# A change to a kernel

A Trainium2 kernel in raw Bass. Each change is traced through the code before it is run; then its result is given, and at the end why.

## The inputs

From the reference program:

~~~python
D_MODEL = 2048
BATCH = 1
SEQ = 512
DEPTH = 1
DEC_BATCH = 8
DEC_SEQ = 1
PAST_LEN = 4096
PAGE_SIZE = 128
MIX_WIDTH = D_MODEL
W_LRU = MIX_WIDTH // 2
LRU_HEADS = 8
LRU_HD = W_LRU // LRU_HEADS
CONV_W = 4
LRU_C = 8.0
W_POOL = MIX_WIDTH - W_LRU
POOL_WINDOWS = (2, 4, 8, 16)
POOL_GROUPS = len(POOL_WINDOWS)
POOL_GD = W_POOL // POOL_GROUPS
POOL_BUF = max(POOL_WINDOWS) - 1
D_FF = 4 * D_MODEL
EPS = 1e-6
kernel_name = "hymba_rglru_pool_decode_step"
_drawn_inputs = setup_inputs
def setup_inputs(seed: int = 0) -> dict:
    key = jax.random.key(seed)
    ks = jax.random.split(key, 24)
    f32 = jnp.float32
    nrm = lambda k, s, sc: jax.random.normal(k, s, f32) * sc
    a0 = jax.random.uniform(ks[10], (DEPTH, W_LRU), f32, 0.9, 0.999)
    base = a0 ** (1.0 / LRU_C)
    lru_lambda = jnp.log(base) - jnp.log1p(-base)
    return {
        "x_prompt": nrm(ks[0], (BATCH, SEQ, D_MODEL), 1.0),
        "x_sample": nrm(ks[1], (DEC_BATCH, DEC_SEQ, D_MODEL), 1.0),
        "state_lru_h": nrm(ks[2], (DEPTH, DEC_BATCH, W_LRU), 0.5),
        "state_conv": nrm(ks[3], (DEPTH, DEC_BATCH, CONV_W - 1, W_LRU), 1.0),
        "state_pool": nrm(ks[4], (DEPTH, DEC_BATCH, POOL_BUF, W_POOL), 1.0),
        "norm_mix_g": 1.0 + nrm(ks[5], (DEPTH, D_MODEL), 0.02),
        "w_in": nrm(ks[6], (DEPTH, D_MODEL, 2 * W_LRU + W_POOL), D_MODEL ** -0.5),
        "conv_w": nrm(ks[7], (DEPTH, CONV_W, W_LRU), CONV_W ** -0.5),
        "conv_b": nrm(ks[8], (DEPTH, W_LRU), 0.01),
        "w_rg_a": nrm(ks[9], (DEPTH, LRU_HEADS, LRU_HD, LRU_HD), LRU_HD ** -0.5),
        "b_rg_a": nrm(ks[11], (DEPTH, W_LRU), 0.01),
        "w_rg_x": nrm(ks[12], (DEPTH, LRU_HEADS, LRU_HD, LRU_HD), LRU_HD ** -0.5),
        "b_rg_x": nrm(ks[13], (DEPTH, W_LRU), 0.01),
        "lru_lambda": lru_lambda,
        "w_pool": nrm(ks[14], (DEPTH, POOL_GROUPS, POOL_GD, POOL_GD), POOL_GD ** -0.5),
        "pool_scale": 0.5 + nrm(ks[15], (DEPTH, W_POOL), 0.05),
        "w_out": nrm(ks[16], (DEPTH, MIX_WIDTH, D_MODEL), MIX_WIDTH ** -0.5),
        "norm_mlp_g": 1.0 + nrm(ks[17], (DEPTH, D_MODEL), 0.02),
        "w_up": nrm(ks[18], (DEPTH, D_MODEL, D_FF), D_MODEL ** -0.5),
        "w_down": nrm(ks[19], (DEPTH, D_FF, D_MODEL), D_FF ** -0.5),
        "norm_final_g": 1.0 + nrm(ks[20], (D_MODEL,), 0.02),
    }
def setup_inputs(seed=0):
    import zlib
    import numpy as np
    out = dict(_drawn_inputs(seed))
    spreads = {}
    factors = {'b_rg_a': 23.486, 'b_rg_x': 8.0, 'norm_mlp_g': 3.25, 'norm_final_g': 8.248}
    for name, (base, spread) in spreads.items():
        noise = np.random.default_rng([zlib.crc32(name.encode()), seed]).standard_normal(out[name].shape)
        drawn = base * np.exp(spread * noise) if base else spread * noise
        out[name] = __import__('jax').numpy.asarray(drawn.astype(out[name].dtype))
    for name, factor in factors.items():
        out[name] = (out[name] * factor).astype(out[name].dtype)
    return out
~~~

## The kernel

This version passes the check below. Parts that the changes do not touch are left out, as marked.

~~~python
from contextlib import ExitStack
import concourse.bass as bass
from concourse import mybir
F32 = mybir.dt.float32
F32R = mybir.dt.float32r
ALU = mybir.AluOpType
ACT = mybir.ActivationFunctionType
AX_X = mybir.AxisListType.X
P = 128
D = 2048
KC = D // P
PROMPT = 512
SAMPLES = 8
TOK = PROMPT + SAMPLES
HALF = TOK // 2
W_LRU = 1024
HEADS = W_LRU // P
CONV_W = 4
WINDOWS = (2, 4, 8, 16)
POOL_BUF = 15
GROUPS = 4
EPS = 1e-6
UNIT = 2 * 256
RING = 4
PAIR_UNITS = 8
IN_PAIRS, OUT_PAIRS = 12, 8
HALF_COLS = PROMPT // 2
FF = 8192
KP = KC // 2
UP_PAIRS = FF // 256
DOWN_KP = FF // 256
PRODUCTS, FORMS = 7, 7
SLOTS, D_RING, WINDOW = 3, 3, 8
A11, S3, A12, A22, S1, S2, S4 = range(FORMS)
PRODUCT_FORM = (A11, S1, A12, S3, S4, S2, A22)
BANK_A, BANK_C, BANK_B, BANK_D = range(4)
PRODUCT_BANK = (BANK_A, BANK_B, BANK_A, BANK_C, BANK_B, BANK_D, BANK_C)
PRODUCT_OPENS = (True, True, False, True, False, True, False)
SEGMENTS = [(n, 0, n) for n in range(1, OUT_PAIRS)]
SEGMENTS += [(0, 0, KP // 2), (0, KP // 2, KP)]
SEGMENTS += [(n, 8 * g + n, min(8 * g + n + 8, DOWN_KP)) for g in range(4) for n in range(OUT_PAIRS) if g + n]
D_UNITS = [(seg, kp) for seg, (_, first, end) in enumerate(SEGMENTS) for kp in range(first, end)]
FIRST_USE, LAST_USE = {}, {}
for _u, (_seg, _kp) in enumerate(D_UNITS):
    FIRST_USE.setdefault(_kp, _u)
    LAST_USE[_kp] = _u
SEG_END = {_seg: _u for _u, (_seg, _) in enumerate(D_UNITS)}
FIRST_SEG = {_n: min(_s for _s, _x in enumerate(SEGMENTS) if _x[0] == _n) for _n in range(OUT_PAIRS)}
X2_SEG = len(SEGMENTS) - 3 * OUT_PAIRS
LAST_SEG = len(SEGMENTS) - OUT_PAIRS
def down_buf(seg):
    return seg % 2
def turn_at(kp):
    return max(FIRST_USE[kp] - 4, D_RING - 1 + kp)
H_HIGH_AT, H_LOW_AT, WORK_AT, Y_HIGH_AT, Y_LOW_AT = (n * KC * TOK * 4 for n in range(5))
W_AT = 5 * KC * TOK * 4
AUX_AT = W_AT + 3 * RING * UNIT * 4
LAST_AT = AUX_AT + 3 * UNIT * 4
ARENA = LAST_AT + (1 + SAMPLES + 3 + SAMPLES + POOL_BUF + SAMPLES) * HEADS * 4
FORM_SET = FORMS * HALF * 4
PAIR_BYTES = 2 * TOK * 4
STAGE_AT = 6 * 2 * FORM_SET
FREE_Y = 2 * FORM_SET
SQRT_2_OVER_PI = 0.7978845608028654
GELU_CUBIC = 0.044715
EXT = 3 + TOK + CONV_W * SAMPLES + 1
EXT_S = 3 + TOK
CONV = EXT_S + CONV_W * (SAMPLES - 1) + 1
PEXT = POOL_BUF + TOK + (POOL_BUF + 1) * SAMPLES
PEXT_S = POOL_BUF + TOK
ROWS_OF = {}
_at = 0
for _name, _n in (("g_mix", KC), ("g_mlp", KC), ("g_final", KC), ("conv_w", CONV_W * HEADS), ("conv_b", HEADS),
                  ("b_a", HEADS), ("b_x", HEADS), ("lam", HEADS), ("pool_scale", HEADS)):
    ROWS_OF[_name] = _at
    _at += _n
VECTORS = _at
ST_LRU, ST_CONV = 0, SAMPLES * HEADS
ST_POOL = ST_CONV + SAMPLES * 3 * HEADS
ST_COLS = ST_POOL + SAMPLES * POOL_BUF * HEADS
class Order:
    def __init__(self, eng, sem):
        self.eng, self.sem, self.count, self.shift = eng, sem, 0, 0
    def mark(self, ins):
        ins.then_inc(self.sem, 1)
        self.count += 1
    def settle(self):
        self.eng.wait_ge(self.sem, self.shift + self.count)
    def enter(self, turn, per_turn):
        self.saved, self.base, self.per_turn = self.shift, self.count, per_turn
        self.shift = self.shift + turn * per_turn
    def leave(self, turns):
        assert self.count - self.base == self.per_turn, (self.count - self.base, self.per_turn)
        self.shift, self.count = self.saved, self.base + turns * self.per_turn
def build(nc, x_prompt, x_sample, state_lru_h, state_conv, state_pool, norm_mix_g, w_in, conv_w, conv_b,
# ... lines 96 to 98 left out
    with ExitStack() as ctx:
        def sb(name, shape, dt=F32):
            return ctx.enter_context(nc.sbuf_tensor(name, shape, dt))
        def sem(name):
            return ctx.enter_context(nc.semaphore(name))
        sb("arena", [P, ARENA // 4])
        arena_at = nc.sbuf_base - ARENA
        def at_byte(name, offset, shape, dt=F32):
            return nc.alloc_sbuf_tensor_at(name, shape, dt, offset=arena_at + offset)
        h_high = at_byte("h_high", H_HIGH_AT, [P, KC, TOK], F32R)
        h_low = at_byte("h_low", H_LOW_AT, [P, KC, TOK], F32R)
# ... lines 110 to 120 left out
        pool_last = at_byte("pool_last", LAST_AT + (4 + 2 * SAMPLES) * HEADS * 4, [P, POOL_BUF + SAMPLES, HEADS])
        x2 = [at_byte(f"x2_{b}", STAGE_AT + b * PAIR_BYTES, [P, 2, TOK]) for b in range(2)]
        blocks = at_byte("blocks", STAGE_AT + 2 * PAIR_BYTES, [P, 4, HALF])
        sums = at_byte("sums", AUX_AT + 2 * UNIT * 4, [P, 3, HALF])
        sets = [at_byte(f"forms{o}", o * 2 * FORM_SET, [P, 2, FORMS, HALF], F32R) for o in range(6)]
        late_high, late_low = (at_byte(f"forms67_{part}", at, [P, 2, FORMS, HALF], F32R)
                               for part, at in (("high", Y_HIGH_AT), ("low", Y_LOW_AT)))
        s_high = [v[:, 0] for v in sets] + [late_high[:, n] for n in range(2)]
        s_low = [v[:, 1] for v in sets] + [late_low[:, n] for n in range(2)]
        even_rows = [at_byte(f"even_rows{b}", at, [P, KP, 256])
                     for b, at in enumerate((Y_HIGH_AT + FREE_Y, W_AT))]
        odd_rows = [at_byte(f"odd_rows{b}", at + KP * 256 * 4, [P, KP, 256])
                    for b, at in enumerate((Y_HIGH_AT + FREE_Y, W_AT))]
        t_sum = at_byte("t_sum", AUX_AT, [P, KP, P])
        slot_at = (Y_LOW_AT + FREE_Y, Y_LOW_AT + FREE_Y + 2 * KP * P * 4, W_AT + 2 * KP * 256 * 4)
        u_high = [at_byte(f"u_high{b}", at, [P, KP, P], F32R) for b, at in enumerate(slot_at)]
        u_low = [at_byte(f"u_low{b}", at + KP * P * 4, [P, KP, P], F32R) for b, at in enumerate(slot_at)]
        parts = at_byte("product_parts", STAGE_AT + 2 * PAIR_BYTES, [P, 4, HALF])
        p1_copy, p5_copy, p57, u2 = (parts[:, n] for n in range(4))
        f_out = [at_byte(f"f_out{b}", STAGE_AT + b * PAIR_BYTES, [P, 4, HALF]) for b in range(2)]
        d_raw = at_byte("d_raw", Y_HIGH_AT + FREE_Y, [P, D_RING, UNIT])
        d_high = at_byte("d_high", Y_HIGH_AT + FREE_Y + D_RING * UNIT * 4, [P, D_RING, 2, 256], F32R)
        d_low = at_byte("d_low", Y_HIGH_AT + FREE_Y + 2 * D_RING * UNIT * 4, [P, D_RING, 2, 256], F32R)
        window_at = [W_AT] + [b * 2 * PAIR_BYTES for b in range(WINDOW - 1)]
        f_high = [at_byte(f"f_high{b}", at, [P, 2, TOK], F32R) for b, at in enumerate(window_at)]
        f_low = [at_byte(f"f_low{b}", at + PAIR_BYTES, [P, 2, TOK], F32R) for b, at in enumerate(window_at)]
        x2_back = [at_byte(f"x2_back{b}", STAGE_AT + b * PAIR_BYTES, [P, 2, TOK]) for b in range(2)]
        resid = at_byte("resid", Y_LOW_AT, [P, KC, TOK])
        rstd = sb("rstd", [P, TOK])
        scratch = sb("scratch", [P, 4, TOK])
        ident = sb("ident", [P, P])
        ones = sb("ones", [P, P])
        vec = sb("vec", [P, P])
        half_bias = sb("half_bias", [P, 2 * HEADS])
        lru_c = sb("lru_c", [P, 2, HEADS])
        tiny = sb("tiny", [P, 4, HEADS])
        xs_t = sb("xs_t", [P, P])
        xs_rows = sb("xs_rows", [P, P])
        inv_count = sb("inv_count", [P, POOL_BUF])
        sumsq = sb("sumsq", [P, 5])
        sq_parts = sb("sq_parts", [P, 4, 4])
        sel = sb("sel", [P, SAMPLES])
        r_final = sb("r_final", [P, 4, 5])
        ps = ctx.enter_context(nc.psum_tensor("ps", [P, 8, 512], F32))
        flat = area[:].rearrange("p k t -> p (k t)")
        x_rows = flat[:, 0:4 * D].rearrange("p (t d) -> p t d", t=4)
        STATE_CHUNKS = 3 + SAMPLES
        state_rows = flat[:, 0:STATE_CHUNKS * P].rearrange("p (n f) -> p n f", n=STATE_CHUNKS)
        at = [0]
        def work(cols):
            at[0] += 2 * cols
            return flat[:, at[0] - 2 * cols:at[0]].rearrange("p (h t) -> p h t", h=2)
        conv_in = work(EXT)
        q = flat[:, 0:2 * TOK].rearrange("p (h t) -> p h t", h=2)
# ... lines 175 to 181 left out
        pooled, head_fix = work(TOK), work(POOL_BUF)
        y_rows = resid[:, :, 0:PROMPT]
        sample_squares = aux_raw[:].rearrange("p (a t) -> p a t", a=4)
        samples_y, samples_out = xs_rows, xs_t
        x_t_dram = nc.dram_tensor("x_t_spill", (KC, P, PROMPT), F32).ap()
        x2_dram = nc.dram_tensor("x2_spill", (OUT_PAIRS, P, 2, TOK), F32).ap()
        f_dram = nc.dram_tensor("f_spill", (DOWN_KP, P, 2, TOK), F32).ap()
# ... lines 189 to 210 left out
        lru_y, y_hi, y_lo = sem("lru_y"), sem("y_hi"), sem("y_lo")
        pooled_ready, pooled_hi, pooled_lo, pool_mm = (sem("pooled_ready"), sem("pooled_hi"), sem("pooled_lo"),
                                                       sem("pool_mm"))
        last_ready, last_t, last_copied = sem("last_ready"), sem("last_t"), sem("last_copied")
        x_back = [sem(f"x_back{b}") for b in range(2)]
        x2_out = [sem(f"x2_out{b}") for b in range(2)]
        pair_evac = sem("pair_evac")
        blocks_ready, sums_ready, out_sq, sq_summed = sem("blocks_ready"), sem("sums_ready"), sem("out_sq"), sem("sq_summed")
        s_hi, s_lo = sem("s_hi"), sem("s_lo")
        rows_in = [[sem(f"{which}_rows_in{b}") for b in range(2)] for which in ("even", "odd")]
        t_ready = {r: sem(f"t_ready{r}") for r in (1, 3, 5, 6)}
        u_hi, u_lo, u_used = sem("u_hi"), sem("u_lo"), sem("u_used")
        p1_copied, p5_copied, p57_ready, u2_ready = sem("p1_copied"), sem("p5_copied"), sem("p57_ready"), sem("u2_ready")
        c11_ready, c_ready, f_relu, f_ready = sem("c11_ready"), sem("c_ready"), sem("f_relu"), sem("f_ready")
        f_out_sent = [sem(f"f_out_sent{b}") for b in range(2)]
        r2_ready = sem("r2_ready")
        d_in = [sem(f"d_in{b}") for b in range(D_RING)]
        d_hi, d_lo, d_used = sem("d_hi"), sem("d_lo"), sem("d_used")
        f_landed = [sem(f"f_landed{b}") for b in range(2)]
        f_hi, f_lo, d_evac = sem("f_hi"), sem("f_lo"), sem("d_evac")
        x2_landed = [sem(f"x2_landed{b}") for b in range(2)]
        f_scaled, x2_added = sem("f_scaled"), sem("x2_added")
        final_sq, final_scaled, final_total = sem("final_sq"), sem("final_scaled"), sem("final_total")
        final_rstd, y_t, y_even, y_odd = sem("final_rstd"), sem("y_t"), sem("y_even"), sem("y_odd")
        y_stored, last_added, samples_sq, samples_ready = (sem("y_stored"), sem("last_added"), sem("samples_sq"),
                                                           sem("samples_ready"))
        states_stored = sem("states_stored")
        def bank(buf, tile):
            return ps[:, 4 * buf + 2 * tile:4 * buf + 2 * tile + 2, 0:HALF]
        def up_block(m, r):
            b = m % 2
            return (even_rows[b][:, :, 0:P], t_sum[:], odd_rows[b][:, :, 0:P], even_rows[b][:, :, P:256],
                    odd_rows[b][:, :, P:256], t_sum[:], odd_rows[b][:, :, 0:P])[r]
        def halves(v):
            return v.rearrange("p (a t) -> p a t", a=2)
        def column(name, c, step=None):
            return vec[:, bass.ds(ROWS_OF[name] + c, 1)]
        w_in_v = w_in[0].rearrange("(k p) e -> p k e", p=P)
        w_out_v = w_out[0].rearrange("(k p) e -> p k e", p=P)
        w_up_v = w_up[0].rearrange("(u i p) e -> p i u e", p=P, i=2)
        w_down_v = w_down[0].rearrange("(k p) e -> p k e", p=P)
        def pool_group(n):
            return len(WINDOWS) - 1 - n
        def y_row(slot):
            return slot if slot < HEADS else HEADS + 2 * pool_group((slot - HEADS) // 2) + slot % 2
        block = ctx.enter_context(nc.Block())
        @block.sync
        def _(sp):
            def load_x(b):
                sp.dma_start(x_rows[:, :, b * 512:(b + 1) * 512],
                             x_prompt[0, :, b * 512:(b + 1) * 512].rearrange("(t p) d -> p t d", p=P)).then_inc(x_in[b], 16)
# ... lines 262 to 272 left out
            def load(n, j, src, first=False):
                if not first:
                    sp.wait_ge(hi_ready, 8 * n + (j - 3))
                    sp.wait_ge(lo_ready, 8 * n + (j - 3))
                    sp.sem_inc(loads, 1)
                sp.dma_start(raw[:, j % RING, :].rearrange("p (k e) -> p k e", k=2), src).then_inc(raw_in[j % RING], 16)
            def load_heads(i):
                sp.dma_start(aux_raw[:, 0:256].rearrange("p (h e) -> p h e", h=2),
                             w_rg_a[0, bass.ds(2 * i, 2)].rearrange("h p e -> p h e")).then_inc(aux_in, 16)
                sp.dma_start(aux_raw[:, 256:512].rearrange("p (h e) -> p h e", h=2),
                             w_rg_x[0, bass.ds(2 * i, 2)].rearrange("h p e -> p h e")).then_inc(aux_in, 16)
            def load_x_unit(i, j, first=False):
                load(2 * i, j, w_in_v[:, 2 * j:2 * j + 2, bass.ds(256 * i, 256)], first)
            def heads_turn(i, first):
                for j in range(RING + 2 if first else 0, PAIR_UNITS):
                    load_x_unit(i, j)
                if first:
                    sp.wait_ge(small_t, 1)
                else:
                    sp.wait_ge(aux_hi, i)
                    sp.wait_ge(aux_lo, i)
                    sp.sem_inc(loads, 1)
                load_heads(i)
                for j in range(PAIR_UNITS):
                    load(2 * i + 1, j, w_in_v[:, 2 * j:2 * j + 2, bass.ds(W_LRU + 256 * i, 256)])
# ... lines 298 to 318 left out
            with sp.Fori(0, OUT_PAIRS) as o:
                for j in range(PAIR_UNITS):
                    load(IN_PAIRS + o, j, w_out_v[:, y_row(2 * j):y_row(2 * j) + 2, bass.ds(256 * o, 256)])
            for m in range(UP_PAIRS):
                b = m % 2
                for i, rows in enumerate((even_rows, odd_rows)):
# ... lines 325 to 331 left out
                    sp.dma_start(rows[b][:], w_up_v[:, i, :, 256 * m:256 * m + 256]).then_inc(rows_in[i][b], 16)
            for u, (seg, kp) in enumerate(D_UNITS):
                n = SEGMENTS[seg][0]
                if u < D_RING:
                    sp.wait_ge(u_lo, PRODUCTS * (UP_PAIRS - 1))
                else:
                    sp.wait_ge(d_lo, u - D_RING + 1)
                sp.dma_start(d_raw[:, u % D_RING, :].rearrange("p (k e) -> p k e", k=2),
                             w_down_v[:, 2 * kp:2 * kp + 2, 256 * n:256 * n + 256]).then_inc(d_in[u % D_RING], 16)
            for m in range(16):
                c, t = m // 4, m % 4
# ... lines 343 to 348 left out
        def _(pool):
# ... lines 350 to 372 left out
            def load_x2(o):
                pool.dma_start(x2[o % 2][:, :, 0:PROMPT],
                               x_t_dram[2 * o:2 * o + 2].rearrange("k p t -> p k t")).then_inc(x_back[o % 2], 16)
# ... lines 376 to 389 left out
            for o in range(OUT_PAIRS):
                pool.wait_ge(pair_evac, 5 + o)
                pool.dma_start(x2_dram[o], x2[o % 2][:]).then_inc(x2_out[o % 2], 16)
                if o < OUT_PAIRS - 2:
                    pool.wait_ge(blocks_ready, 2 * o + 2)
                    pool.wait_ge(out_sq, o + 1)
                    pool.wait_ge(x2_out[o % 2], 16 * (o // 2 + 1))
                    load_x2(o + 2)
            def load_f(kp):
                pool.wait_ge(f_out_sent[kp % 2], 16 * (kp // 2 + 1))
                pool.dma_start(f_in[kp % 2], f_dram[kp]).then_inc(f_landed[kp % 2], 16)
            for m in range(UP_PAIRS):
                pool.wait_ge(f_ready, m + 1)
                pool.dma_start(f_dram[m], f_out[m % 2][:].rearrange("p (k a) t -> p k (a t)", k=2)).then_inc(f_out_sent[m % 2], 16)
                if m == 8:
                    pool.wait_ge(r2_ready, 1)
                    load_f(0)
                    load_f(1)
            for kp in range(2, DOWN_KP):
                pool.wait_ge(f_hi, kp - 1)
                pool.wait_ge(f_lo, kp - 1)
                load_f(kp)
                n = kp - 2 * KP
                if 0 <= n < OUT_PAIRS:
                    if n < 2:
                        pool.wait_ge(x2_out[n], 16 * (OUT_PAIRS // 2))
                        pool.wait_ge(f_out_sent[n], 16 * (UP_PAIRS // 2))
                    else:
                        pool.wait_ge(x2_added, n - 1)
                    pool.dma_start(x2_back[n % 2][:], x2_dram[n]).then_inc(x2_landed[n % 2], 16)
            pool.wait_ge(states_stored, 16 * (6 + 2 * SAMPLES))
        @block.tensor
        def _(pe):
            def unit(n, j, buf, high, low):
                pe.wait_ge(hi_ready, 8 * n + (j + 1))
                pe.wait_ge(lo_ready, 8 * n + (j + 1))
                s = j % RING
                for kk in range(2):
                    k = 2 * j + kk
                    first, last = k == 0, k == KC - 1
                    for t in range(2):
                        wh, wl = (w[:, s, kk, t * P:(t + 1) * P] for w in (w_high, w_low))
                        for a in range(2):
                            out = ps[:, 4 * buf + 2 * t + a, 0:HALF]
                            pe.matmul(out, wh, high[:, k, a * HALF:(a + 1) * HALF], start=first, stop=False)
                        for a in range(2):
                            out = ps[:, 4 * buf + 2 * t + a, 0:HALF]
                            pe.matmul(out, wh, low[:, k, a * HALF:(a + 1) * HALF], start=False, stop=False)
                        for a in range(2):
                            out = ps[:, 4 * buf + 2 * t + a, 0:HALF]
                            mm = pe.matmul(out, wl, high[:, k, a * HALF:(a + 1) * HALF], start=False, stop=last)
                mm.then_inc(unit_used, 1)
            def split_product(banks, w_col, terms, done):
                for a in range(2):
                    out = ps[:, banks + a, 0:HALF]
                    for m, (slot, col) in enumerate(terms):
                        wh, wl = aux_high[:, col:col + P], aux_low[:, col:col + P]
                        xh = y_high[:, bass.ds(slot, 1), a * HALF:(a + 1) * HALF]
                        xl = y_low[:, bass.ds(slot, 1), a * HALF:(a + 1) * HALF]
                        pe.matmul(out, wh, xh, start=(m == 0), stop=False)
                        pe.matmul(out, wh, xl, start=False, stop=False)
                        mm = pe.matmul(out, wl, xh, start=False, stop=(m == len(terms) - 1))
                if done is not None:
                    mm.then_inc(done, 1)
            def gates(i, h):
                if h == 0:
                    pe.wait_ge(xc_hi, i + 1)
                    pe.wait_ge(xc_lo, i + 1)
                    pe.wait_ge(aux_hi, i + 1)
                    pe.wait_ge(aux_lo, i + 1)
                else:
                    pe.wait_ge(gates_tanh, 4 * i + 2)
                split_product(0, h * P, [(2 * i + h, h * P)], None)
                split_product(2, (2 + h) * P, [(2 * i + h, (2 + h) * P)], gates_mm)
            def pool_product(n):
                pe.wait_ge(pooled_hi, n + 1)
                pe.wait_ge(pooled_lo, n + 1)
                pe.wait_ge(aux_hi, 5 + n)
                pe.wait_ge(aux_lo, 5 + n)
                slots = (HEADS + 2 * n, HEADS + 2 * n + 1)
                for t in range(2):
                    split_product(4 * (n % 2) + 2 * t, None, [(slots[k], k * 256 + t * P) for k in range(2)],
                                  pool_mm if t == 1 else None)
            def turn_x(k):
                if k % 4 == 0:
                    pe.wait_ge(x_in[k // 4], 16)
                if k >= 3:
                    pe.wait_ge(x_staged, k - 2)
                for t in range(4):
                    mm = pe.transpose(ps[:, 4 + k % 3, t * P:(t + 1) * P], x_rows[:, t, k * P:(k + 1) * P], ident[:])
                mm.then_inc(x_t, 1)
# ... lines 481 to 513 left out
            def gate_pair(i, first):
                if first:
                    pe.wait_ge(states_copied, 2)
                    pe.wait_ge(mean_ready, 1)
                else:
                    pe.wait_ge(gate_evac, 2 * i)
                for j in range(PAIR_UNITS):
                    unit(2 * i + 1, j, 1, h_high, h_low)
                    if j == 5:
                        gates(i, 0)
                    if j == 6:
                        gates(i, 1)
# ... lines 526 to 542 left out
            def out_unit(o, j, buf):
                unit(IN_PAIRS + o, j, buf, y_high, y_low)
# ... lines 545 to 567 left out
            def product(m, r):
# ... lines 569 to 582 left out
                if r == 6:
                    pe.wait_ge(p57_ready, m + 1)
                for k in range(KP):
                    if m == 0 and r == 0:
                        pe.wait_ge(s_hi, 2 * k + 2)
# ... lines 588 to 591 left out
                    pe.matmul(out, wh, xl, start=False, stop=False, skip_group_check=True)
                    mm = pe.matmul(out, wl, xh, start=False, stop=(k == KP - 1), skip_group_check=True)
                mm.then_inc(u_used, 1)
            for m in range(UP_PAIRS):
                if m == 1:
                    pe.wait_ge(mean_ready, 2)
                for r in range(PRODUCTS):
                    product(m, r)
                    if m == 0 and r == 2:
# ... lines 601 to 606 left out
                        mm.then_inc(total_ready, 1)
            for u, (seg, kp) in enumerate(D_UNITS):
                n, seg_first, seg_end = SEGMENTS[seg]
                if kp == seg_first:
                    if seg < 2:
                        pe.wait_ge(c_ready, UP_PAIRS - 1 + seg)
                        pe.wait_ge(c11_ready, UP_PAIRS - 1 + seg)
                    else:
                        pe.wait_ge(d_evac, seg - 1)
                pe.wait_ge(d_hi, u + 1)
                pe.wait_ge(d_lo, u + 1)
                pe.wait_ge(f_hi, kp + 1)
                pe.wait_ge(f_lo, kp + 1)
                fh, fl = f_high[kp % WINDOW], f_low[kp % WINDOW]
                for kk in range(2):
                    opens = kp == seg_first and kk == 0
                    closes = kp == seg_end - 1 and kk == 1
                    for t in range(2):
                        wh, wl = (w[:, u % D_RING, kk, t * P:(t + 1) * P] for w in (d_high, d_low))
                        outs = [ps[:, 4 * down_buf(seg) + 2 * t + a, 0:HALF] for a in range(2)]
                        for a in range(2):
                            pe.matmul(outs[a], wh, fh[:, kk, a * HALF:(a + 1) * HALF], start=opens, stop=False)
# ... lines 629 to 633 left out
            def totals(col, tiles):
                for t in range(4):
                    for a in range(2):
                        mm = pe.matmul(ps[:, 0, col + t:col + t + 1], scratch[:, tiles + a, t * P:(t + 1) * P], ones[:, 0:1],
                                       start=(a == 0), stop=(a == 1))
                return mm
            def turn_back(m):
                c, t = m // 4, m % 4
                if t == 0:
                    pe.wait_ge(final_scaled, 2 * c + (3 if c == 3 else 2))
                if m >= 7:
                    pe.wait_ge(y_even if (m - 7) % 2 == 0 else y_odd, (m - 7) // 2 + 1)
                for f in range(4):
                    mm = pe.transpose(ps[:, 1 + m % 7, f * P:(f + 1) * P], resid[:, 4 * c + f, t * P:(t + 1) * P],
                                      ident[:])
                mm.then_inc(y_t, 1)
            pe.wait_ge(d_evac, len(SEGMENTS) - 1)
            pe.wait_ge(final_sq, OUT_PAIRS - 1)
            totals(0, 2)
# ... lines 653 to 657 left out
            pe.matmul(ps[:, 0, 8:9], sample_squares[:, 0, :], ones[:, 0:1], start=True, stop=True).then_inc(final_total, 1)
            pe.wait_ge(d_evac, len(SEGMENTS))
            for m in range(3, 16):
                turn_back(m)
# ... lines 662 to 665 left out
        def _(act):
            order = Order(act, act_order)
            def convert(n, j, first=False):
                act.wait_ge(raw_in[j % RING], 32 * n + 16 * (j // RING + 1))
                if not first:
                    act.wait_ge(unit_used, 8 * n + (j - 3))
                act.activation(w_high[:, j % RING].rearrange("p k e -> p (k e)"), raw[:, j % RING, :],
                               ACT.Copy).then_inc(hi_ready, 1)
            def convert_aux(m, landed, user, used):
                act.wait_ge(aux_in, landed)
                if user is not None:
                    act.wait_ge(user, used)
                act.activation(aux_high[:], aux_raw[:], ACT.Copy).then_inc(aux_hi, 1)
            def root(m):
                act.wait_ge(mean_ready, m)
                act.activation(scratch[:, 1, :], scratch[:, 0, :], ACT.Sqrt).then_inc(root_ready, 1)
            def squares(j):
                b = j // 2
                act.wait_ge(x_in[b], 16)
                for t in (2 * (j % 2), 2 * (j % 2) + 1):
                    act.wait_ge(sumsq_ready, 4 * b + t + 1)
                    act.activation(ps[:, 7, :], x_rows[:, t, b * 512:(b + 1) * 512], ACT.Square,
                                   accum_out=sq_parts[:, t, b:b + 1]).then_inc(sumsq_ready, 1)
# ... lines 689 to 703 left out
            def gate_activations(i, h):
                act.wait_ge(gates_mm, 2 * i + (h + 1))
                act.activation(halves(tanh_a[:, h]), bank(0, 0), ACT.Tanh, scale=0.5,
                               bias=half_bias[:, bass.ds(2 * i + h, 1)]).then_inc(gates_tanh, 1)
                act.activation(halves(tanh_x[:, h]), bank(0, 1), ACT.Tanh, scale=0.5,
                               bias=half_bias[:, bass.ds(2 * i + h + HEADS, 1)]).then_inc(gates_tanh, 1)
                act.wait_ge(gates_tanh, 4 * i + (2 * h + 1))
                act.activation(q[:, h], tanh_a[:, h], ACT.Exp, scale=lru_c[:, 1, bass.ds(2 * i + h, 1)],
                               bias=lru_c[:, 1, bass.ds(2 * i + h, 1)]).then_inc(decay_exp, 1)
                act.activation(tanh_a[:, h], tanh_a[:, h], ACT.Tanh, scale=lru_c[:, 0, bass.ds(2 * i + h, 1)],
                               bias=lru_c[:, 0, bass.ds(2 * i + h, 1)]).then_inc(decay_tanh, 1)
# ... lines 715 to 765 left out
            def pool_result(n):
                act.wait_ge(pool_mm, n + 1)
                for t in range(2):
                    act.activation(halves(y_high[:, HEADS + 2 * n + t, :]), bank(n % 2, t), ACT.Copy,
                                   scale=column("pool_scale", 2 * pool_group(n) + t)).then_inc(y_hi, 1)
            def pool_slot(n, j):
                if j == 2 and n >= 2:
                    pool_result(n - 2)
                if j == 2 and n >= 1:
                    convert_aux(3 + n, 128 + 16 * n, pool_mm if n >= 2 else gates_mm, n - 1 if n >= 2 else 8)
                if j == 6 and n >= 1:
                    act.wait_ge(pooled_ready, n)
                    act.activation(y_high[:, HEADS + 2 * n - 2:HEADS + 2 * n, :], pooled, ACT.Copy).then_inc(pooled_hi, 1)
# ... lines 779 to 784 left out
            def x2_blocks(o):
                act.wait_ge(pair_evac, o + 5)
                act.wait_ge(s_lo, 2 * o)
                for t in range(2):
                    act.activation(blocks[:, 2 * t:2 * t + 2, :], halves(x2[o % 2][:, t, :]), ACT.Copy,
                                   scale=column("g_mlp", 2 * o + t)).then_inc(blocks_ready, 1)
            def x2_squares(o):
                if o == 0:
                    act.wait_ge(spilled[2], 64)
                    act.wait_ge(spilled[3], 64)
                else:
                    act.wait_ge(sq_summed, o)
                act.activation(scratch[:, 2:4, :] if o == 0 else scratch[:, 0:2, :], x2[o % 2][:], ACT.Square).then_inc(out_sq, 1)
            def forms_high(o):
                act.wait_ge(sums_ready, o + 1)
                if o == 6:
                    act.wait_ge(unit_used, 154)
                if o == 7:
                    act.wait_ge(unit_used, 160)
                act.activation(s_high[o][:, 0:4, :], blocks[:], ACT.Copy).then_inc(s_hi, 1)
                act.activation(s_high[o][:, 4:FORMS, :], sums[:], ACT.Copy).then_inc(s_hi, 1)
# ... lines 806 to 831 left out
            def f_free(m):
                if m >= 2:
                    act.wait_ge(f_out_sent[m % 2], 16 * (m // 2))
                else:
                    act.wait_ge(x2_out[m], 16 * (OUT_PAIRS // 2))
                    act.wait_ge(out_sq, OUT_PAIRS - 1 + m)
                    act.wait_ge(blocks_ready, 2 * (OUT_PAIRS - 1 + m))
# ... lines 839 to 859 left out
            def f_squares(m):
                act.wait_ge(c_ready, m + 1)
                act.activation(f_out[m % 2][:, 1:4, :], f_out[m % 2][:, 1:4, :], ACT.Relu).then_inc(f_relu, 1)
                act.wait_ge(c11_ready, m + 1)
                act.wait_ge(f_relu, m + 1)
                act.activation(f_out[m % 2][:], f_out[m % 2][:], ACT.Square).then_inc(f_ready, 1)
# ... lines 866 to 873 left out
            def down_high(u):
                act.wait_ge(d_in[u % D_RING], 16 * (u // D_RING + 1))
                if u >= D_RING:
                    act.wait_ge(d_used, u - D_RING + 1)
                act.activation(d_high[:, u % D_RING].rearrange("p k e -> p (k e)"), d_raw[:, u % D_RING, :],
                               ACT.Copy).then_inc(d_hi, 1)
            def window_high(kp):
                act.wait_ge(f_scaled, kp + 1)
                if kp >= WINDOW:
                    act.wait_ge(d_used, LAST_USE[kp - WINDOW] + 1)
                elif kp >= 1:
                    act.wait_ge(u_used, PRODUCTS * UP_PAIRS)
                else:
                    act.wait_ge(u_lo, PRODUCTS * UP_PAIRS)
                act.activation(f_high[kp % WINDOW][:], f_in[kp % 2], ACT.Copy).then_inc(f_hi, 1)
            def final_steps(p):
                act.wait_ge(d_evac, LAST_SEG + p + 1)
                if p == 0:
                    act.wait_ge(f_lo, DOWN_KP)
                    act.activation(scratch[:, 2:4, :], resid[:, 0:2, :], ACT.Square).then_inc(out_sq, 1)
                    act.wait_ge(out_sq, OUT_PAIRS + 1)
                else:
                    act.wait_ge(final_sq, p)
                    act.activation(scratch[:, 0:2, :], resid[:, 2 * p:2 * p + 2, :], ACT.Square).then_inc(out_sq, 1)
                    act.wait_ge(out_sq, OUT_PAIRS + 1 + p)
                for t in range(2):
# ... lines 900 to 902 left out
            def final_last():
                k = KC - 2
                act.wait_ge(last_added, 1)
                act.wait_ge(final_sq, OUT_PAIRS - 1)
                act.activation(scratch[:, 0, :], resid[:, k, :], ACT.Square).then_inc(out_sq, 1)
                act.wait_ge(d_evac, len(SEGMENTS))
                act.activation(scratch[:, 1, :], resid[:, k + 1, :], ACT.Square).then_inc(out_sq, 1)
                act.wait_ge(samples_sq, 2)
                act.wait_ge(out_sq, 2 * OUT_PAIRS + 1)
                for t in range(2):
                    act.activation(resid[:, k + t, :], resid[:, k + t, :], ACT.Copy,
                                   scale=column("g_final", k + t)).then_inc(final_scaled, 1)
# ... lines 915 to 943 left out
        def _(dve):
# ... lines 945 to 947 left out
            def convert(n, j, first=False):
                dve.wait_ge(hi_ready, 8 * n + (j + 1))
                if not first:
                    dve.wait_ge(unit_used, 8 * n + (j - 3))
                s = j % RING
                dve.tensor_tensor(w_low[:, s].rearrange("p k e -> p (k e)"), raw[:, s, :],
                                  w_high[:, s].rearrange("p k e -> p (k e)").bitcast(F32),
                                  ALU.subtract).then_inc(lo_ready, 1)
            def convert_aux(m):
                dve.wait_ge(aux_hi, m + 1)
                dve.tensor_tensor(aux_low[:], aux_raw[:], aux_high[:].bitcast(F32), ALU.subtract).then_inc(aux_lo, 1)
            def newton(y, v, t, root):
                step(dve.reciprocal(y, root))
                settle()
                step(dve.tensor_tensor(t, y, y, ALU.mult))
                settle()
                step(dve.tensor_tensor(t, t, v, ALU.mult))
                settle()
                step(dve.tensor_scalar(t, t, -0.5, 1.5, ALU.mult, ALU.add))
                settle()
                return dve.tensor_tensor(y, y, t, ALU.mult)
# ... lines 969 to 971 left out
            def stage_x(k):
                dve.wait_ge(x_t, k + 1)
                if k >= 4:
                    dve.wait_ge(spilled[k % 4], 16 * (k // 4))
                    dve.wait_ge(x_hi, k - 3)
                    dve.wait_ge(x_lo, k - 3)
                dve.tensor_copy(scratch[:, k % 4, 0:PROMPT], ps[:, 4 + k % 3, :]).then_inc(x_staged, 1)
# ... lines 979 to 1043 left out
            TAIL_STEPS = 14
# ... lines 1045 to 1088 left out
            GATE_STEPS = 5 + 4 + 3 + 1
            def softplus(part):
# ... lines 1091 to 1118 left out
                if part == 3:
# ... lines 1120 to 1122 left out
                    step(dve.scalar_tensor_tensor(out=s, in0=p, scalar=1.0, in1=s, op0=ALU.add, op1=ALU.mult))
                    step(dve.tensor_scalar(e, lam, -1.0, 0.0, ALU.mult, ALU.max))
                    settle()
                    step(dve.scalar_tensor_tensor(out=e, in0=s, scalar=2.0, in1=e, op0=ALU.mult, op1=ALU.add))
# ... lines 1127 to 1132 left out
            dve.scalar_tensor_tensor(out=tiny[:, 0, :], in0=lam, scalar=-1.0, in1=lam, op0=ALU.mult,
                                     op1=ALU.max).then_inc(lam_ready, 1)
            for j in range(PAIR_UNITS):
                convert(0, j, j < RING)
# ... lines 1137 to 1191 left out
            def pool_result(n):
                for t in range(2):
                    dve.wait_ge(y_hi, 4 + 2 * n + t + 1)
                    y = HEADS + 2 * n + t
                    ins = dve.scalar_tensor_tensor(out=halves(y_low[:, y, :]), in0=bank(n % 2, t),
                                                   scalar=column("pool_scale", 2 * pool_group(n) + t),
                                                   in1=halves(y_high[:, y, :]).bitcast(F32), op0=ALU.mult, op1=ALU.subtract)
                    ins.then_inc(y_lo, 1)
                dve.wait_ge(y_lo, 4 + 2 * n + 2)
                dve.memset(sel[:, 0:1], 0.0).then_inc(pair_evac, 1)
# ... lines 1202 to 1255 left out
            def pool_slot(n, j):
                if j == 2 and n >= 2:
                    pool_result(n - 2)
                if j == 2 and n >= 1:
                    convert_aux(3 + n)
                if n >= 1:
                    pool_steps(n - 1, j)
# ... lines 1263 to 1268 left out
            def x2_add(o):
                x = x2[o % 2]
                dve.wait_ge(x_back[o % 2], 16 * (o // 2 + 1))
                step(dve.tensor_copy(x[:, :, PROMPT:TOK],
                                     xs_t[:].rearrange("p (b c) -> p c b", b=SAMPLES)[:, 2 * o:2 * o + 2, :]))
                settle()
                dve.wait_ge(unit_used, 8 * o + 104)
                v = x[:].rearrange("p k (a t) -> p k a t", a=2)
                dve.tensor_tensor(v, ps[:, 4 * (o % 2):4 * (o % 2) + 4, 0:HALF].rearrange("p (k a) t -> p k a t", a=2), v,
                                  ALU.add).then_inc(pair_evac, 1)
# ... lines 1279 to 1291 left out
            def forms_low(o):
                dve.wait_ge(sums_ready, o + 1)
                dve.wait_ge(s_hi, 2 * o + 1)
                dve.tensor_tensor(s_low[o][:, 0:4, :], blocks[:], s_high[o][:, 0:4, :].bitcast(F32), ALU.subtract).then_inc(s_lo, 1)
                dve.wait_ge(s_hi, 2 * o + 2)
                dve.tensor_tensor(s_low[o][:, 4:FORMS, :], sums[:], s_high[o][:, 4:FORMS, :].bitcast(F32),
                                  ALU.subtract).then_inc(s_lo, 1)
            def squares_add(o):
                dve.wait_ge(out_sq, o + 1)
                if o == 0:
                    dve.memset(sel[:, 0:1], 0.0).then_inc(sq_summed, 1)
                else:
                    dve.wait_ge(sq_summed, o)
                    dve.tensor_tensor(scratch[:, 2:4, :], scratch[:, 2:4, :], scratch[:, 0:2, :], ALU.add).then_inc(sq_summed, 1)
# ... lines 1306 to 1356 left out
            def weights_low(q):
                m, r = divmod(q, PRODUCTS)
                dve.wait_ge(u_hi, q + 1)
                if r in t_ready:
                    dve.wait_ge(t_ready[r], m + 1)
                dve.tensor_tensor(u_low[q % SLOTS][:], up_block(m, r), u_high[q % SLOTS][:].bitcast(F32),
                                  ALU.subtract).then_inc(u_lo, 1)
            def up_sums(q):
# ... lines 1365 to 1377 left out
                if r == 2:
# ... lines 1379 to 1381 left out
                    if c >= 2:
                        dve.wait_ge(f_out_sent[c % 2], 16 * (c // 2))
                    else:
                        dve.wait_ge(x2_out[c], 16 * (OUT_PAIRS // 2))
# ... lines 1386 to 1391 left out
            def mlp_norm():
                dve.wait_ge(total_ready, 2)
                dve.tensor_scalar(halves(scratch[:, 0, :]), ps[:, 4:6, 0:HALF], 1.0 / D, EPS, ALU.mult,
                                  ALU.add).then_inc(mean_ready, 1)
                dve.wait_ge(mean_ready, 2)
                step(dve.reciprocal(rstd[:], scratch[:, 0, :]))
                settle()
                step(dve.tensor_tensor(scratch[:, 1, :], rstd[:], scratch[:, 0, :], ALU.mult))
                settle()
                step(dve.tensor_scalar(scratch[:, 1, :], scratch[:, 1, :], -1.0, 2.0, ALU.mult, ALU.add))
                settle()
                dve.tensor_tensor(rstd[:], rstd[:], scratch[:, 1, :], ALU.mult).then_inc(r2_ready, 1)
# ... lines 1404 to 1410 left out
            squares_add(OUT_PAIRS - 1)
            for turn in range(2, PRODUCTS * UP_PAIRS):
                m, r = divmod(turn, PRODUCTS)
                if r == 0:
# ... lines 1415 to 1426 left out
            def window_scale(kp):
                dve.wait_ge(f_landed[kp % 2], 16 * (kp // 2 + 1))
                dve.wait_ge(r2_ready, 1)
                dve.tensor_tensor(f_in[kp % 2], f_in[kp % 2], rstd[:].unsqueeze(1).broadcast_to([P, 2, TOK]),
                                  ALU.mult).then_inc(f_scaled, 1)
            def window_low(kp):
                dve.wait_ge(f_hi, kp + 1)
                dve.wait_ge(f_scaled, kp + 1)
                dve.tensor_tensor(f_low[kp % WINDOW][:], f_in[kp % 2], f_high[kp % WINDOW][:].bitcast(F32),
                                  ALU.subtract).then_inc(f_lo, 1)
            def down_low(u):
                s = u % D_RING
                dve.wait_ge(d_hi, u + 1)
                if u >= D_RING:
                    dve.wait_ge(d_used, u - D_RING + 1)
                dve.tensor_tensor(d_low[:, s].rearrange("p k e -> p (k e)"), d_raw[:, s, :],
                                  d_high[:, s].rearrange("p k e -> p (k e)").bitcast(F32), ALU.subtract).then_inc(d_lo, 1)
            def down_add(seg):
                n, b = SEGMENTS[seg][0], 4 * down_buf(seg)
                r = resid[:, 2 * n:2 * n + 2, :].rearrange("p k (a t) -> p k a t", a=2)
                v = ps[:, b:b + 4, 0:HALF].rearrange("p (k a) t -> p k a t", a=2)
                dve.wait_ge(d_used, SEG_END[seg] + 1)
                if seg == FIRST_SEG[n]:
                    dve.tensor_copy(r, v).then_inc(d_evac, 1)
                else:
                    dve.wait_ge(d_evac, seg)
                    dve.tensor_tensor(r, v, r, ALU.add).then_inc(d_evac, 1)
                if X2_SEG <= seg < X2_SEG + OUT_PAIRS:
                    dve.wait_ge(d_evac, seg + 1)
                    dve.wait_ge(x2_landed[n % 2], 16 * (n // 2 + 1))
                    r = resid[:, 2 * n:2 * n + 2, :]
                    dve.tensor_tensor(r, r, x2_back[n % 2][:], ALU.add).then_inc(x2_added, 1)
            def final(p):
                if p == 0:
                    dve.wait_ge(out_sq, OUT_PAIRS + 1)
                    dve.memset(sel[:, 0:1], 0.0).then_inc(final_sq, 1)
                else:
                    dve.wait_ge(out_sq, OUT_PAIRS + 1 + p)
                    dve.wait_ge(final_sq, p)
                    dve.tensor_tensor(scratch[:, 2:4, :], scratch[:, 2:4, :], scratch[:, 0:2, :], ALU.add).then_inc(final_sq, 1)
            for u in range(len(D_UNITS)):
                if u == D_RING:
                    window_scale(0)
                    window_low(0)
                    up_sums(PRODUCTS * UP_PAIRS + 1)
                    window_scale(1)
                    up_sums(PRODUCTS * UP_PAIRS + 2)
                for kp in range(1, DOWN_KP):
                    if turn_at(kp) == u:
                        window_low(kp)
                    if turn_at(kp) == u + 1 and kp >= 2:
                        window_scale(kp)
                down_low(u)
                for seg in range(len(SEGMENTS) - 1):
                    if SEG_END[seg] + D_RING == u:
                        down_add(seg)
                        if seg > LAST_SEG:
                            final(seg - LAST_SEG - 1)
            for seg in range(LAST_SEG, len(SEGMENTS) - 1):
                if SEG_END[seg] + D_RING >= len(D_UNITS):
                    down_add(seg)
                    final(seg - LAST_SEG - 1)
            final(OUT_PAIRS - 2)
            dve.wait_ge(final_sq, OUT_PAIRS - 1)
# ... lines 1491 to 1494 left out
            dve.wait_ge(d_used, len(D_UNITS))
            for t, done in enumerate((last_added, d_evac)):
                dve.tensor_tensor(halves(resid[:, KC - 2 + t, :]), bank(1, t), halves(resid[:, KC - 2 + t, :]),
                                  ALU.add).then_inc(done, 1)
            dve.wait_ge(last_added, 1)
            dve.wait_ge(d_evac, len(SEGMENTS))
            tail = resid[:, KC - 2:KC, PROMPT:TOK].unsqueeze(3).broadcast_to([P, 2, SAMPLES, KC])
            dve.tensor_tensor(sample_squares[:, 1:3, :].rearrange("p a (b c) -> p a b c", b=SAMPLES), tail, tail,
                              ALU.mult).then_inc(samples_sq, 1)
# ... lines 1504 to 1522 left out
_INS = ["x_prompt", "x_sample", "state_lru_h", "state_conv", "state_pool", "norm_mix_g", "w_in", "conv_w", "conv_b",
        "w_rg_a", "b_rg_a", "w_rg_x", "b_rg_x", "lru_lambda", "w_pool", "pool_scale", "w_out", "norm_mlp_g", "w_up",
        "w_down", "norm_final_g"]
_OUTS = [(1, 512, 2048), (8, 1, 2048), (1, 1, 1024), (1, 1, 3, 1024), (1, 1, 15, 1024), (1, 8, 1024), (1, 8, 3, 1024),
         (1, 8, 15, 1024)]
def kernel(**inputs):
# ... lines 1529 to 1534 left out
    for name in _INS:
        a = _np.ascontiguousarray(inputs[name])
        arrays[f"in_{name}_dram"] = a
        args.append(nc.dram_tensor(f"in_{name}_dram", a.shape, _mybir.dt.from_np(a.dtype), kind="ExternalInput").ap())
    for i, shape in enumerate(_OUTS):
        args.append(nc.dram_tensor(f"out_{i}_dram", shape, _mybir.dt.float32, kind="ExternalOutput").ap())
    build(nc, *args)
    r = _run(nc, [arrays], core_ids=[0])
    return tuple(r.results[0][f"out_{i}_dram"] for i in range(len(_OUTS)))
~~~

## The check

Each version is built for the chip and then run in the instruction-level simulator with its race detector on. The run must end, and the outputs must be finite and agree with the reference within bounds. A version can fail by a data race, a semaphore race, a deadlock, NaN or inf, wrong values, a read of memory that it has not written, or a refusal by the build. The simulator fills memory that was never written with NaN and refuses most reads of bytes that still belong to an earlier tile.

## Change 1, to the kernel above

~~~diff
--- before.py
+++ after.py
@@ -38,7 +38,8 @@
 PRODUCT_OPENS = (True, True, False, True, False, True, False)
 SEGMENTS = [(n, 0, n) for n in range(1, OUT_PAIRS)]
 SEGMENTS += [(0, 0, KP // 2), (0, KP // 2, KP)]
-SEGMENTS += [(n, 8 * g + n, min(8 * g + n + 8, DOWN_KP)) for g in range(4) for n in range(OUT_PAIRS) if g + n]
+SEGMENTS += [(n, 8 * g + n, min(8 * g + n + 8, 3 * KP)) for g in range(3) for n in range(OUT_PAIRS) if g + n]
+SEGMENTS += [(n, 3 * KP, DOWN_KP) for n in range(OUT_PAIRS)]
 D_UNITS = [(seg, kp) for seg, (_, first, end) in enumerate(SEGMENTS) for kp in range(first, end)]
 FIRST_USE, LAST_USE = {}, {}
 for _u, (_seg, _kp) in enumerate(D_UNITS):
@@ -51,7 +52,9 @@
 def down_buf(seg):
     return seg % 2
 def turn_at(kp):
-    return max(FIRST_USE[kp] - 4, D_RING - 1 + kp)
+    if kp < 3 * KP:
+        return max(FIRST_USE[kp] - 4, D_RING - 1 + kp)
+    return LAST_USE[kp - WINDOW] + 4
 H_HIGH_AT, H_LOW_AT, WORK_AT, Y_HIGH_AT, Y_LOW_AT = (n * KC * TOK * 4 for n in range(5))
 W_AT = 5 * KC * TOK * 4
 AUX_AT = W_AT + 3 * RING * UNIT * 4
@@ -144,7 +147,6 @@
         window_at = [W_AT] + [b * 2 * PAIR_BYTES for b in range(WINDOW - 1)]
         f_high = [at_byte(f"f_high{b}", at, [P, 2, TOK], F32R) for b, at in enumerate(window_at)]
         f_low = [at_byte(f"f_low{b}", at + PAIR_BYTES, [P, 2, TOK], F32R) for b, at in enumerate(window_at)]
-        x2_back = [at_byte(f"x2_back{b}", STAGE_AT + b * PAIR_BYTES, [P, 2, TOK]) for b in range(2)]
         resid = at_byte("resid", Y_LOW_AT, [P, KC, TOK])
         rstd = sb("rstd", [P, TOK])
         scratch = sb("scratch", [P, 4, TOK])
@@ -229,7 +231,7 @@
         f_landed = [sem(f"f_landed{b}") for b in range(2)]
         f_hi, f_lo, d_evac = sem("f_hi"), sem("f_lo"), sem("d_evac")
         x2_landed = [sem(f"x2_landed{b}") for b in range(2)]
-        f_scaled, x2_added = sem("f_scaled"), sem("x2_added")
+        f_scaled = sem("f_scaled")
         final_sq, final_scaled, final_total = sem("final_sq"), sem("final_scaled"), sem("final_total")
         final_rstd, y_t, y_even, y_odd = sem("final_rstd"), sem("y_t"), sem("y_even"), sem("y_odd")
         y_stored, last_added, samples_sq, samples_ready = (sem("y_stored"), sem("last_added"), sem("samples_sq"),
@@ -409,14 +411,12 @@
                 pool.wait_ge(f_hi, kp - 1)
                 pool.wait_ge(f_lo, kp - 1)
                 load_f(kp)
-                n = kp - 2 * KP
+                n = kp - 2 * KP - 2
                 if 0 <= n < OUT_PAIRS:
                     if n < 2:
                         pool.wait_ge(x2_out[n], 16 * (OUT_PAIRS // 2))
-                        pool.wait_ge(f_out_sent[n], 16 * (UP_PAIRS // 2))
-                    else:
-                        pool.wait_ge(x2_added, n - 1)
-                    pool.dma_start(x2_back[n % 2][:], x2_dram[n]).then_inc(x2_landed[n % 2], 16)
+                    pool.wait_ge(d_evac, X2_SEG + n + 1)
+                    pool.dma_start(resid[:, 2 * n:2 * n + 2, :], x2_dram[n], accum_op=ALU.add).then_inc(x2_landed[n % 2], 16)
             pool.wait_ge(states_stored, 16 * (6 + 2 * SAMPLES))
         @block.tensor
         def _(pe):
@@ -1450,12 +1450,9 @@
                     dve.tensor_copy(r, v).then_inc(d_evac, 1)
                 else:
                     dve.wait_ge(d_evac, seg)
+                    if X2_SEG + OUT_PAIRS <= seg < LAST_SEG:
+                        dve.wait_ge(x2_landed[n % 2], 16 * (n // 2 + 1))
                     dve.tensor_tensor(r, v, r, ALU.add).then_inc(d_evac, 1)
-                if X2_SEG <= seg < X2_SEG + OUT_PAIRS:
-                    dve.wait_ge(d_evac, seg + 1)
-                    dve.wait_ge(x2_landed[n % 2], 16 * (n // 2 + 1))
-                    r = resid[:, 2 * n:2 * n + 2, :]
-                    dve.tensor_tensor(r, r, x2_back[n % 2][:], ALU.add).then_inc(x2_added, 1)
             def final(p):
                 if p == 0:
                     dve.wait_ge(out_sq, OUT_PAIRS + 1)
~~~

### Trace

1. Hunks in order.
- `SEGMENTS`: the g = 3 staircase goes. Groups g = 0..2 are now clipped at `3 * KP` = 24, and eight segments `(n, 24, 32)` are appended. This touches `D_UNITS`, `FIRST_USE`, `LAST_USE` and `SEG_END`.
- `turn_at`: for kp >= 24 it returns `LAST_USE[kp - WINDOW] + 4`.
- `x2_back` buffers at `STAGE_AT` are removed.
- Semaphore `x2_added` is removed.
- Pool loop: `n = kp - 2 * KP - 2`. The waits on `f_out_sent` and `x2_added` are removed and a wait on `d_evac` is added. The DMA becomes an accumulating one from `x2_dram[n]` into `resid[:, 2n:2n+2, :]`, signalling `x2_landed[n % 2]`.
- `down_add`: segments 24..31 wait on `x2_landed`, and the DVE addition of `x2_back` is removed.

2. Segment arithmetic. Segments 0..6 have 28 units and 7..8 have 8. Segments 9..15 have 56 and 16..23 have 64. The g = 2 group `(n, 16+n, 24)` has 8+7+...+1 = 36 units, and the last group has 64. The sum is 256, as before (28+8+56+64+64+36). The segment count is 7+2+23+8 = 40, so `X2_SEG` = 16 and `LAST_SEG` = 32 keep their meaning. Does each n cover kp 0..31 exactly once? For n = 7: 0..6, 7..14, 15..22, 23, 24..31. For n = 0: 0..3, 4..7, 8..15, 16..23, 24..31. Yes, and no segment is empty.

3. Window slots. Segments 24..31 start at units 156, 164, 171, 177, 182, 186, 189, 191, which are also `LAST_USE[16..23]`. So `turn_at(24..31)` = 160, 168, 175, 181, 186, 190, 193, 195. First uses of kp 24..31 are units 192..199, all later. `window_high(kp)` waits `d_used >= LAST_USE[kp - 8] + 1`; for kp = 31 that is 192. In turn 195 DVE has already passed `down_low(194)`, whose wait is `d_used >= 192`. The same equality holds for every kp >= 24, so no conversion waits for a unit whose weights are still to be split. The ACT loop that calls `window_high` is in a left-out stretch and cannot be checked line by line.

4. Do two turns clash at the boundary? `FIRST_USE[23]` = 163, so `turn_at(23)` = 159. In turn 159 the kp loop runs `window_low(23)` first and then `window_scale(24)`, since `turn_at(24)` = u + 1. `f_in[1]` and `f_in[0]` differ, and `f_scaled` rises in order. `load_f(24)` needs `f_lo >= 23`, met by `window_low(22)` in turn 151. At the end, `window_scale(31)` is in turn 194; `load_f(31)` needs `f_lo >= 30`, met by `window_low(29)` in turn 190. These close.

5. PSUM buffers with short segments. PE starts segment seg after `d_evac >= seg - 1`. Segment 31 (unit 191) needs segment 29 evacuated; `down_add(29)` runs in turn 188+3 = 191, after `down_low(191)`, which needs only unit 188. Segment 32 (unit 192) needs `down_add(30)`, in turn 193, which needs unit 190. `down_add(31)` is in turn 194, after unit 191. None needs a PE unit behind its own wait. Segments 32..38 end at 199, 207, ..., 247, so they are added in turns 202..250 and the trailing `range(LAST_SEG, ...)` loop adds nothing. `final(0..5)` come with segments 33..38, and `final(6)` follows. The counts hold.

6. Can Pool's new wait starve `load_f`? For n the wait is `d_evac >= 17 + n`, met by `down_add(16 + n)` in turn 102 + 8n. The next load, kp = 19 + n, is wanted by `window_scale(19 + n)`: turn 126 for n = 0 (against 102), 159 for n = 5 (against 142), 174 for n = 7 (against 158). DVE never waits on the blocked load first. The other direction: `down_add(24)` in turn 166 waits for n = 0, issued after `load_f(18)`, which needs `window_low(16)` in turn 103. `down_add(31)` in turn 194 waits for n = 7, issued after `load_f(25)`, which needs `window_low(23)` in turn 159. No cycle.

7. Bytes of `resid`. The accumulate reads and writes pair n after `d_evac >= 16 + n + 1`, so segment 16 + n has been added. The next access to that pair is `down_add(24 + n)`, whose intent is to wait for `x2_landed`. Other segments between touch other pairs. The source `x2_dram[n]` is covered by `x2_out[n] >= 64` for n = 0 and 1, and Pool's program order carries that to later n. The removed `f_out_sent` wait protected `x2_back` aliasing `f_out`; `resid` starts at `Y_LOW_AT`, outside that staging area. An accumulating DMA must come from GpSimd by the Trainium skill's DMA page; it does, with both sides float32.

8. Semaphore `x2_landed`. Pool issues n = 0, 2, 4, 6 on `x2_landed[0]` and n = 1, 3, 5, 7 on `x2_landed[1]`. DVE waits 16 for n = 0, 32 for n = 2, and so on. Is DMA n known to have landed before DMA n + 2 is issued? The removed `pool.wait_ge(x2_added, n - 1)` gave that: for n = 2 it required the addition of pair 0, which itself followed `x2_landed[0] >= 16`. What remains for n = 2 is `d_evac >= 19`, met in turn 118, plus `f_hi` and `f_lo` of `load_f(20)`. The first wait on `x2_landed[0]` anywhere in the printed code is in `down_add(24)`, turn 166. So nothing orders the landing of n = 0 before the issue of n = 2.

9. Does queue order close it? Both DMAs leave from Pool. The Trainium skill's DMA page says that two DMAs through one engine are not ordered in completion. It also says that when two in flight share a semaphore, early engine completions of the later one can fill the count of the earlier. By turn 166 n = 0 is wanted, while n = 2 (118), n = 4 (134) and n = 6 (150, with `load_f(24)` needing turn 151) may already be issued. All four can add to `x2_landed[0]`, so `wait_ge(x2_landed[0], 16)` can be met by increments of n = 2, 4 or 6. The odd semaphore has the same shape: n = 3, 5 and 7 are issuable by turn 159, before the wait of turn 173.

10. Comparison with neighbouring rings. `load_f(kp)` waits on `f_hi` and `f_lo` >= kp - 1, so the previous transfer on its `f_landed` semaphore was consumed. `d_raw` reloads wait on `d_lo`. `load_x2(o + 2)` waits on `blocks_ready` and `out_sq`. Those rings keep one transfer in flight per semaphore; the changed one does not.

11. Weighing. Segment coverage, window turns, PSUM buffers and progress all close. The surviving fault is the wait on `x2_landed`, independent of schedule: the program allows several DMAs to meet a single threshold. Its consequence would be a race on `resid` between the accumulate and `down_add(24 + n)`, but the semaphore ambiguity precedes it, and in a simulated schedule the data would probably have landed long before, leaving the values right. The forecast is a semaphore race on `x2_landed`. Left-out lines could matter if they still named `x2_added` or `x2_back`, which nothing printed suggests.

Verdict before the run: it fails with a semaphore race (chance of passing: 13 in 100).

### Result

The version passed the check. It also gave the right result on a Trainium2 chip.

## Why change 1 passed

A near version deadlocked:

~~~text
DeadlockException: Deadlock detected!
simulate(): machine quiescent with 5 timeline(s) still parked — deadlock:
  Core 0: DVE waits for PL, PL waits for DVE.
  The program has branches, so an instruction said to be still to come may never run.
  Core 0: DVE is stuck at I-23892 (EventSemaphore, just before kernel.py:1430): f_landed0 (Sem208) is 128 and must be >= 144. PL I-1483 (DMACopy, kernel.py:402) would add 16, but comes 2 instructions after I-1479, where PL is stuck; 7 more instructions would add to it.
[cut]
~~~

From that version to this one:

~~~diff
--- before.py
+++ after.py
@@ -412,5 +412,5 @@
                 pool.wait_ge(f_lo, kp - 1)
                 load_f(kp)
-                n = kp - 2 * KP + 1
+                n = kp - 2 * KP - 2
                 if 0 <= n < OUT_PAIRS:
                     if n < 2:
~~~

The accumulating DMA for pair n is issued on Pool right after a `load_f`, behind `pool.wait_ge(d_evac, X2_SEG + n + 1)`. While Pool waits there it sends no later `f_in` tile, so DVE must reach `down_add(16 + n)`, in turn 102 + 8n, without needing one.

With `n = kp - 2 * KP - 2`, pair 0 follows `load_f(18)`. The next load, kp = 19, is first wanted in turn 126.

With `+ 1`, pair 0 follows `load_f(15)`. `window_scale(16)` runs in turn 102 and waits `f_landed[0] >= 144`. `down_add(16)` comes later in that same turn. The message shows exactly this: `f_landed0` is 128, needs 144, and DVE and PL wait on each other.

The shared `x2_landed` is safe too. `window_scale(24)` in turn 159 waits for f tile 24, issued after pairs 0 to 5. By the Trainium skill's DMA page, all 16 engines post for a GpSimd DMA, and each increment lands only after that engine's earlier writes. So pair 0 has landed before `down_add(24)` in turn 166. Likewise `window_scale(26)` in turn 174 covers pair 7 before turn 194. That the race detector credits this order is likely, not shown by the message.

The trace in hindsight. The forecast was wrong. Step 9 went wrong. It correctly found that several accumulates may be in flight on `x2_landed[0]`, and then assumed `wait_ge(x2_landed[0], 16)` could be met while pair 0 was still landing. It used the page's warning on shared semaphores but not the same page's rule that a completion increment is strongly ordered behind every earlier write of its engine.

The interleaved `load_f` DMAs carry that order to DVE, through `dve.wait_ge(f_landed[kp % 2], 16 * (kp // 2 + 1))`. Step 6 already had the turns needed: window turns against addition turns. Setting turn 159 beside turn 166 would have shown pairs 0 to 5 landed before the first wait.

Step 11's "independent of schedule" is false for the same reason, and step 10's comparison proves no fault. Step 6, the check on Pool blocking, is right and closes the risk that the near version met.

To carry over. When a DMA with a new wait is placed in a queue that also feeds a ring, compare the turn that meets the wait with the turn that first wants the next load. Before calling a shared semaphore ambiguous, look for later GpSimd DMAs on all 16 engines whose completion the consumer has already awaited.
